# A change to a kernel

A Trainium2 kernel in Tile. Each change is traced through the code before it is run; then its result is given, and at the end why.

## The inputs

From the reference program:

~~~python
D_MODEL = 1024
BATCH = 1
SEQ = 512
DEPTH = 2
N_MIXERS = 2
EPS = 1e-6
NEG_INF = -1e30
HG_HEADS = 8
HG_DK = 128
HG_DV = D_MODEL // HG_HEADS
HG_CHUNK = 64
NSA_HEADS = 16
NSA_KV = 4
NSA_GROUP = NSA_HEADS // NSA_KV
NSA_HD = D_MODEL // NSA_HEADS
CMP_LEN = 32
CMP_STRIDE = 16
SEL_LEN = 64
SEL_TOPK = 16
WINDOW = 512
Q_BLOCK = 32
FORCED_SCORE = 1e4
D_FF = 2816
CONV_W = 3
DEPTH_2 = 1
FFN_RES_WEIGHT = 0.5
CONV_DIM = D_MODEL
CONV_K = 3
GLA_HEADS = 4
GLA_DK = D_MODEL // 2 // GLA_HEADS
GLA_DV = D_MODEL // GLA_HEADS
GLA_QK = GLA_HEADS * GLA_DK
GLA_V = GLA_HEADS * GLA_DV
GATE_RANK = 16
GATE_TAU = 16.0
CHUNK = 64
IN_SIZES = (CONV_DIM, CONV_DIM, CONV_DIM, GLA_QK, GLA_QK, GLA_V, GATE_RANK, GLA_V, D_MODEL, D_MODEL)
IN_COLS = sum(IN_SIZES)
SPLIT_POINTS = tuple(int(s) for s in np.cumsum(IN_SIZES)[:-1])
_drawn_inputs = setup_inputs
def setup_inputs(seed=0):
    out = dict(first_inputs(seed))
    for name, value in second_inputs(seed + 1).items():
        if name != "x":
            out[name + "_2"] = value
    return out
def setup_inputs(seed=0):
    import zlib
    import numpy as np
    out = dict(_drawn_inputs(seed))
    spreads = {}
    factors = {'norm_mix': 4.277,
     'norm_ffn': 4.864,
     'hg_gnorm': 8.0,
     'nsa_cmp_pe': 4.323,
     'ffn_conv_b': 7.454,
     'norm_ffn1_g_2': 5.104,
     'norm_mix_g_2': 2.9,
     'gate_b_2': 4.664,
     'gla_norm_g_2': 96.659,
     'norm_ffn2_g_2': 36.008,
     'final_norm_g_2': 20.286}
    for name, (base, spread) in spreads.items():
        noise = np.random.default_rng([zlib.crc32(name.encode()), seed]).standard_normal(out[name].shape)
        drawn = base * np.exp(spread * noise) if base else spread * noise
        out[name] = __import__('jax').numpy.asarray(drawn.astype(out[name].dtype))
    for name, factor in factors.items():
        out[name] = (out[name] * factor).astype(out[name].dtype)
    return out
~~~

## The kernel

This version passes the check below. Parts that the changes do not touch are left out, as marked.

~~~python
import heapq
from contextlib import ExitStack
import numpy as np
import concourse.bacc as bacc
import concourse.bass as bass
import concourse.tile as tile
from concourse import mybir
from concourse.bass_utils import run_bass_kernel_spmd
from concourse.masks import make_identity
F32 = mybir.dt.float32
F32R = mybir.dt.float32r
I32 = mybir.dt.int32
AF = mybir.ActivationFunctionType
OP = mybir.AluOpType
# ... lines 15 to 17 left out
KT = 8
DFF = 2816
FT = 22
EPS = 1e-6
# ... lines 22 to 27 stand in the diff
        self.done = False
class Weave:
    def __init__(self):
# ... lines 31 to 34 left out
    def spawn(self, gen, delay=0.0):
        task = Task(gen)
        self.n += 1
        heapq.heappush(self.q, (self.t + delay, self.n, task))
        return task
# ... lines 40 to 54 left out
    def wait(self, task):
        assert not self.busy
        while not task.done:
            self.t = max(self.t, self.q[0][0])
            self._step()
    def wait_in(self, task):
        while not task.done:
            yield 0.5
class Builder:
    def __init__(self, tc, I, out, ctx):
# ... lines 65 to 67 left out
        self.out = out
        self.wv = Weave()
        self.sb = ctx.enter_context(tc.tile_pool(name="sb", bufs=1))
# ... lines 71 to 76 stand in the diff
    def big(self, tag, dt=F32):
        return self.t([128, 8, 512], tag, 1, dt)
    def w2(self, dt=F32):
        return self.t([128, 512], "w2", W2_BUFS, dt)
    def pg(self, shape=None):
        self.nm += 1
        return self.ps.tile(shape or [128, 512], F32, name=f"pg_{self.nm}", tag="g", bufs=4)
    def pa(self, i, shape=None):
        self.nm += 1
        return self.ps.tile(shape or [128, 512], F32, name=f"pa{i}_{self.nm}", tag=f"a{i}", bufs=1)
# ... lines 87 to 94 left out
    def w_dma(self):
# ... lines 96 to 99 left out
        ap, r0, nk, c0, ncol = self.wb[i]
        raw = self.t([128, nk, ncol], "raw", RAW_BUFS)
        src = ap[r0 * 128:(r0 + nk) * 128, c0:c0 + ncol].rearrange("(k p) m -> p k m", p=128)
        self.nc.sync.dma_start(raw, src)
        self.w_raw[i] = raw
    def w_split(self, i, slow=True):
# ... lines 106 to 108 left out
        while i != self.w_split_i:
            yield 0.3
        _, _, nk, _, ncol = self.wb[i]
        raw = self.w_raw.pop(i)
# ... lines 113 to 125 stand in the diff
        self.w_dma()
        self.w_dma()
        for i in range(HL_BUFS):
            self.w_task[i] = self.wv.spawn(self.w_split(i))
    def w_get(self, want):
        i = self.w_use_i
        assert self.wb[i][1:] == want[1:] and str(self.wb[i][0]) == str(want[0]), (self.wb[i], want)
        self.w_use_i += 1
        self.wv.wait(self.w_task.pop(i))
        return self.w_hl.pop(i)
# ... lines 136 to 150 left out
        mm(o, wh, xh, start=first, stop=False)
        mm(o, wh, xl, start=False, stop=False)
        mm(o, wl, xh, start=False, stop=last)
    def fm(self, X, jobs, halves=False, kint=False, waits=()):
        xh, xl = X
        got = [(self.w_get(b), b, ev) for b, ev in jobs]
        parts = HALVES if halves else FULL
        for i, (lo, hi) in enumerate(parts):
            n = hi - lo
            if halves and i < len(waits):
                self.wv.wait(waits[i])
            for (h, l), b, ev in got:
                nk, ncol = b[2], b[4]
                mts = [(m, min(128, ncol - m * 128)) for m in range((ncol + 127) // 128)]
                groups = [mts] if kint else [[m] for m in mts]
                for grp in groups:
                    pss = [self.pg() for _ in grp]
                    for k in range(nk):
                        for (m, mw), p in zip(grp, pss):
                            c = slice(m * 128, m * 128 + mw)
                            self.mm3(p[:mw, :n], h[:, k, c], l[:, k, c], xh[:, k, lo:hi], xl[:, k, lo:hi],
                                     k == 0, k == nk - 1)
                            self.wv.pe(3 * n * 0.000424)
                    for (m, mw), p in zip(grp, pss):
                        ev(m, p, lo, hi)
                if i == len(parts) - 1:
                    self.w_done()
    def tm(self, X, jobs, halves=False, waits=()):
        xh, xl = X
        got = [(self.w_get(b), b, ev) for b, ev in jobs]
        order = [(j, t) for j in range(len(got)) for t in range(4)]
        if halves:
            order.sort(key=lambda a: (a[1] // 2, a[0]))
        for i, (j, t) in enumerate(order):
            if halves and i % (2 * len(got)) == 0 and i // (2 * len(got)) < len(waits):
                self.wv.wait(waits[i // (2 * len(got))])
            (h, l), b, ev = got[j]
            nk, n = b[2], b[4]
            p = self.pg()
            for k in range(nk):
                tk = slice(t * 128, t * 128 + 128)
                mm = self.nc.tensor.matmul
                mm(p[:, :n], xh[:, k, tk], h[:, k, :], start=k == 0, stop=False)
                mm(p[:, :n], xh[:, k, tk], l[:, k, :], start=False, stop=False)
                mm(p[:, :n], xl[:, k, tk], h[:, k, :], start=False, stop=k == nk - 1)
                self.wv.pe(3 * n * 0.000424)
            ev(t, p)
            if t == 3:
                self.w_done()
    def split(self, h, l, src, engine="act"):
        if engine == "act":
            self.nc.scalar.activation(h, src, AF.Copy)
        else:
            self.nc.vector.tensor_copy(h, src)
        self.nc.vector.tensor_tensor(l, src, h.bitcast(F32), op=OP.subtract)
    def norm_new(self, double=None):
        self.n_acc = self.w2()
        self.n_sq7 = self.w2()
        self.n_double = double
# ... lines 210 to 228 left out
    def norm_sum(self, lo, hi, ps, acc, sq7):
        mm = self.nc.tensor.matmul
        for j in range(lo // 128, hi // 128):
            c = slice(j * 128, j * 128 + 128)
            mm(ps[:, c], acc[:, c], self.ones, start=True, stop=False)
            mm(ps[:, c], sq7[:, c], self.ones, start=False, stop=True)
            self.wv.pe(0.43)
    def rstd(self, ps, lo, hi):
# ... lines 237 to 239 left out
        sums = ps.rearrange("p (j m) -> p j m", m=128)[:, a:b, 0]
        nc.scalar.activation(r[:, a:b], sums, AF.Sqrt, bias=self.eps, scale=1.0 / D)
        nc.vector.reciprocal(r[:, a:b], r[:, a:b])
        return r
    def bcast(self, ps, r, lo, hi):
        for j in range(lo // 128, hi // 128):
# ... lines 246 to 268 stand in the diff
            self.norm_sum(lo, hi, ps2, self.n_acc2, self.n_sq72)
        r = self.rstd(ps, lo, hi)
        if self.n_double is not None:
            a, b = lo // 128, hi // 128
            r2, t = self.t([128, 4], "rstd", 6), self.t([128, 4], "rstd", 6)
            nc.vector.tensor_tensor(t[:, a:b], r[:, a:b], r[:, a:b], op=OP.mult)
            nc.vector.tensor_tensor(t[:, a:b], t[:, a:b], ps2.rearrange("p (j m) -> p j m", m=128)[:, a:b, 0],
                                    op=OP.mult)
# ... lines 277 to 301 stand in the diff
        make_identity(nc, self.ident)
        self.ones = self.t([128, 128], "ones")
# ... lines 304 to 306 left out
    def params(self):
# ... lines 308 to 310 left out
        groups = [
            [("c", 8), ("norm_mix", 16), ("hg_lb", 16), ("hg_gnorm", 1), ("norm_ffn", 16), ("final_norm", 8)],
# ... lines 313 to 321 left out
        for gi, g in enumerate(groups):
            n = sum(m for _, m in g)
            st = self.t([128, 128], "pst", 1)
# ... lines 325 to 338 left out
    def P(self, name, off=0, n=8):
        c = self.pcol[name] + off
        return self.PT[:, c:c + n]
# ... lines 342 to 366 left out
    def ada_mac(self, acc, w, k, first):
# ... lines 368 to 370 left out
        else:
            nc.vector.scalar_tensor_tensor(acc, w, self.cact[:, k:k + 1], acc, op0=OP.mult, op1=OP.add)
    def ada_first_load(self):
        self.ada0 = []
        src = self.I["ada_w"][0].rearrange("(k p) m -> p k m", p=128)
        for i, j in enumerate((2, 3, 0, 1)):
            w = self.big(f"b{i}")
            for k in (0, 4):
                self.nc.sync.dma_start(w[:, k:k + 4], src[:, k:k + 4, j * 512:j * 512 + 512])
            self.ada0.append((j, w))
    def ada_first(self):
        self.mod = self.t([128, 96], "mod")
        for i, (j, w) in enumerate(self.ada0):
            acc = self.w2()
# ... lines 385 to 391 stand in the diff
        def load():
            if todo:
                j, k = todo.pop(0)
                w = self.w2()
                self.nc.scalar.dma_start(w, src[:, k, j * 512:j * 512 + 512])
                tiles.append(w)
        load()
        load()
        yield 6.0
        for j in js:
            acc = self.w2()
            for k in range(KT):
# ... lines 404 to 410 stand in the diff
        c = layer * 48 + which * 8
        return self.mod[:, c:c + 8]
    def gs(self, name, layer, which):
        t = self.t([128, 8], "gs", 3)
        self.nc.vector.scalar_tensor_tensor(t, self.m(layer, which), 1.0, self.P(name, layer * 8),
                                            op0=OP.add, op1=OP.mult)
        return t
    def resid(self, first_mt, scale, norm):
        nc = self.nc
        def ev(m, p, lo, hi):
            mt = first_mt + m
            x = self.x[:, mt, lo:hi]
            sc = scale if isinstance(scale, float) else scale[:, mt:mt + 1]
            if scale == 1.0 and isinstance(scale, float):
                nc.vector.tensor_tensor(x, p[:, :hi - lo], x, op=OP.add)
            else:
                nc.vector.scalar_tensor_tensor(x, p[:, :hi - lo], sc, x, op0=OP.mult, op1=OP.add)
            if norm:
                self.norm_add(mt, lo, hi)
        return ev
    def out_proj(self, X, blocks, scale, norm=True, after_half=None, kint_first=True, nhalf=2):
        nb = len(blocks)
        nf = nb - nhalf if norm else nb
        for i in range(nf):
            self.fm(X, [(blocks[i], self.resid(i * 2, scale, norm))], kint=kint_first and i == 0)
        if not norm:
            return
        jobs = [(blocks[i], self.resid(i * 2, scale, norm)) for i in range(nf, nb)]
        b, base = jobs[-1]
        def ev(m, p, lo, hi):
            base(m, p, lo, hi)
            if m == 1:
# ... lines 443 to 460 stand in the diff
        self.hg_mask = {}
        masks = self.t([128, 8, 128], "hmask", 1, I32)
        for m in (0, 1, 2, 4, 8, 16, 32, 64):
# ... lines 464 to 466 left out
            else:
# ... lines 468 to 471 left out
                nc.gpsimd.affine_select(v[:, :, 1, :], v[:, :, 1, :], pattern=[[-2 * m, nb], [0, m]],
                                        compare_op=OP.is_ge, fill=0.0, base=0, channel_multiplier=1)
                nc.gpsimd.affine_select(v[:, :, 1, :], v[:, :, 1, :], pattern=[[2 * m, nb], [0, m]],
                                        compare_op=OP.is_ge, fill=0.0, base=m - 1, channel_multiplier=-1)
                src = f
# ... lines 477 to 483 stand in the diff
        for a in range(2):
            base = par * 6 + a * 3
            sl = lambda i: B[i // 8][:, i % 8, :]
            st.append(dict(h=pair * 2 + a, q=sl(base), k=sl(base + 1), f=sl(base + 2),
                           g=sl(12 + a * 2), sc=sl(13 + a * 2)))
        ch = lambda ap: ap.rearrange("p (c t) -> p c t", t=128)
        def scores(s, a, m):
            p = self.pa(a, [128, 4, 128])
# ... lines 492 to 496 left out
        for a, s in enumerate(st):
            nc.gpsimd.memset(s["sc"], 0.0)
        for a, s in enumerate(st):
            scores(s, a, 0)
        for a, s in enumerate(st):
# ... lines 502 to 504 left out
        yield 1.2
        m = 1
# ... lines 507 to 513 stand in the diff
                qv = s["q"].rearrange("p (b h m) -> p b h m", h=2, m=m)
                kv = s["k"].rearrange("p (b h m) -> p b h m", h=2, m=m)
# ... lines 516 to 518 left out
                                        T[:, :, 1:2].to_broadcast([128, nb, m]), op=OP.mult)
                T2 = s["g"][:, s["off"]:s["off"] + nb]
# ... lines 521 to 527 stand in the diff
            pt = self.pa(a)
            for c in range(3):
                nc.tensor.transpose(pt[:, c * 128:c * 128 + 128], s["k"][:, c * 128:c * 128 + 128], self.ident)
                self.wv.pe(0.11)
            kt = s["f"]
            nc.scalar.activation(kt[:, :384], pt[:, :384], AF.Copy)
            yield 0.5
            pk = self.pa(2)
            for c in range(3):
                mm(pk[:, c * 128:c * 128 + 128], kt[:, c * 128:c * 128 + 128], v[:, c, h * 128:h * 128 + 128],
                   start=True, stop=True)
                self.wv.pe(0.22)
            S_ = self.w2().rearrange("p (c d) -> p c d", d=128)
            nc.vector.tensor_copy(S_[:, 0], pk[:, 0:128])
            for c in (1, 2):
                nc.vector.scalar_tensor_tensor(S_[:, c], S_[:, c - 1], s["T"][:, c:c + 1],
                                               pk[:, c * 128:c * 128 + 128], op0=OP.mult, op1=OP.add)
            yield 0.8
            po = self.pa(3)
            for c in range(4):
                cc = slice(c * 128, c * 128 + 128)
                mm(po[:, cc], v[:, c, h * 128:h * 128 + 128], s["sc"][:, cc], start=True, stop=c == 0)
                self.wv.pe(0.22)
# ... lines 551 to 557 stand in the diff
            pr = self.pa(2)
            for j in range(4):
# ... lines 560 to 563 left out
        yield 0.5
        for a, s in enumerate(st):
            r = s["r"]
            nc.scalar.activation(r, r, AF.Sqrt, bias=self.eps, scale=1.0 / 128)
            nc.vector.reciprocal(r, r)
        yield 0.8
        for a, s in enumerate(st):
# ... lines 571 to 578 stand in the diff
        blk = lambda c: (w, 0, 8, c, 256)
        v = self.t([128, 4, 1024], "b0")
        o = self.big("b1")
        B = [self.big("b2"), self.big("b3")]
        def ev_v(i):
# ... lines 584 to 634 stand in the diff
        out = []
        for a, b in self.ROUNDS:
            for t in range(a, b, 2):
                out += [(up, 0, 8, t * 128, 256), (up, 0, 8, DFF + t * 128, 256)]
            out += [(down, a, b - a, i * 256, 256) for i in range(4)]
        return out
    def ffn(self, X, waits, up, down, scale, after, conv=None):
        nc = self.nc
# ... lines 643 to 648 stand in the diff
                edge = {}
                def ev_a(m, p, lo, hi):
                    n = hi - lo
                    f = t + m
                    if (m, 0) not in act:
                        act[m, 0] = self.w2()
                        if conv is not None:
                            act[m, 1] = self.w2()
                    s_ = act[m, 0]
                    if conv is None:
                        nc.scalar.activation(s_[:, lo:hi], p[:, :n], AF.Silu)
# ... lines 660 to 662 left out
                    nc.scalar.activation(c[:, lo:hi], p[:, :n], AF.Identity, scale=w(2), bias=cb[:, f:f + 1])
                    for j, d in ((1, 1), (0, 2)):
                        nc.vector.scalar_tensor_tensor(c[:, lo + d:hi], p[:, :n - d], w(j), c[:, lo + d:hi],
                                                       op0=OP.mult, op1=OP.add)
                    if lo:
                        e = edge[m]
                        nc.vector.scalar_tensor_tensor(c[:, lo:lo + 2], e, w(0), c[:, lo:lo + 2],
                                                       op0=OP.mult, op1=OP.add)
                        nc.vector.scalar_tensor_tensor(c[:, lo:lo + 1], e[:, 1:2], w(1), c[:, lo:lo + 1],
                                                       op0=OP.mult, op1=OP.add)
# ... lines 673 to 675 left out
                    nc.scalar.activation(s_[:, lo:hi], c[:, lo:hi], AF.Silu)
                def ev_v(m, p, lo, hi):
                    s_ = act[m, 0]
                    f = t - a + m
                    nc.vector.tensor_tensor(s_[:, lo:hi], s_[:, lo:hi], p[:, :hi - lo], op=OP.mult)
# ... lines 681 to 689 stand in the diff
    def nsa_tables(self):
        nc = self.nc
        self.E = self.w2()
        nc.gpsimd.iota(self.E, pattern=[[-1, 512]], base=384, channel_multiplier=1,
                       allow_small_or_imprecise_dtypes=True)
        nc.gpsimd.affine_select(self.E, self.E, pattern=[[-1, 512]], compare_op=OP.is_ge, fill=1e33,
                                base=384, channel_multiplier=1)
        self.Ec = self.t([128, 4, 32], "Ec")
        nc.gpsimd.iota(self.Ec, pattern=[[128, 4], [-16, 32]], base=0, channel_multiplier=1,
                       allow_small_or_imprecise_dtypes=True)
        nc.vector.tensor_scalar(self.Ec, self.Ec, -15.5, None, op0=OP.add)
        nc.gpsimd.affine_select(self.Ec, self.Ec, pattern=[[128, 4], [-16, 32]], compare_op=OP.is_ge,
                                fill=1e33, base=-31, channel_multiplier=1)
# ... lines 703 to 708 left out
        nc.gpsimd.affine_select(self.tm0, self.tm0, pattern=[[0, 1]], compare_op=OP.is_ge, fill=0.0,
                                base=-31, channel_multiplier=1)
# ... lines 711 to 715 left out
        for c in range(2):
# ... lines 717 to 722 left out
            w2 = small[:64, c * 128:c * 128 + 64]
# ... lines 724 to 728 left out
            pt = self.t([128, 32], f"cpe_{c}")
# ... lines 730 to 766 left out
    def nsa(self, X, waits):
        nc, mm, wv = self.nc, self.nc.tensor.matmul, self.wv
        w = self.I["nsa_w_in"][0]
        blk = lambda c: (w, 0, 8, c, 48 if c == 2560 else 256)
# ... lines 771 to 778 left out
        def ev_v(br):
            def ev(t, p):
                pv = p[:, :256].rearrange("p (g d) -> p g d", g=4)
                nc.scalar.activation(V[:, br, t, :, 0:64], pv, AF.Copy)
                nc.vector.tensor_tensor(V[:, br, t, :, 64:128], pv, V[:, br, t, :, 0:64].bitcast(F32),
                                        op=OP.subtract)
            return ev
        def ev_gate(m, p, lo, hi):
            gf = self.w2()
            nc.scalar.activation(gf[:48], p[:48], AF.Sigmoid)
            pt = self.pa(0)
# ... lines 790 to 795 left out
        def ev_c(c):
            def ev(m, p, lo, hi):
                pv = p.rearrange("p (n l) -> p n l", l=16)
                for e in range(2):
                    r = slice(e * 64, e * 64 + 64)
                    g = m * 2 + e
                    uv = U[:, c, g].rearrange("p (n l) -> p n l", l=16)
                    pe = self.cpe[c][r]
                    nc.vector.tensor_tensor(uv[0:64], pv[r], pe[:, None, 0:16].to_broadcast([64, 32, 16]), op=OP.add)
                    nc.vector.tensor_tensor(uv[64:128, 0:31], pv[r, 1:32],
                                            pe[:, None, 16:32].to_broadcast([64, 31, 16]), op=OP.add)
            return ev
        def ev_k(br):
            def ev(m, p, lo, hi):
                e0, e1 = m * 2, m * 2 + 1
                tmp = self.w2(F32R)
                nc.scalar.activation(K[0:64, br, e0], p[0:64], AF.Copy)
                nc.vector.tensor_tensor(K[64:128, br, e0], p[0:64], K[0:64, br, e0].bitcast(F32), op=OP.subtract)
                nc.scalar.activation(tmp[64:128], p[64:128], AF.Copy)
                nc.vector.tensor_tensor(K[64:128, br, e1], p[64:128], tmp[64:128].bitcast(F32), op=OP.subtract)
                nc.vector.tensor_copy(K[0:64, br, e1], tmp[64:128])
            return ev
        def ev_q(i):
            def ev(m, p, lo, hi):
                nc.scalar.activation(Q[:, i * 2 + m, :], p, AF.Copy, scale=-0.125)
            return ev
        nc.gpsimd.memset(U[64:128, :, :, 496:512], 0.0)
        self.tm(X, [(blk(1792), ev_v(0)), (blk(2304), ev_v(1))], halves=True, waits=waits)
        self.fm(X, [(blk(2560), ev_gate)])
        self.fm(X, [(blk(1024), ev_c(0))])
        self.fm(X, [(blk(1280), ev_c(1))])
        comp = wv.spawn(self.nsa_compress(U, kcp, vcr), 1.5)
        self.fm(X, [(blk(1536), ev_k(0))])
        self.fm(X, [(blk(2048), ev_k(1))])
        for i in range(4):
            self.w_hold = i == 3
# ... lines 832 to 837 stand in the diff
        b3 = self.big("b3", F32R)
        PTB = [[b3[:, (b * 2 + i) * 2:(b * 2 + i) * 2 + 2, :].rearrange("p a (j t) -> p (a j) t", j=2)
# ... lines 840 to 845 left out
        def pack(h):
# ... lines 847 to 851 left out
            nc.scalar.activation(A[r], src, AF.Copy)
# ... lines 853 to 857 left out
        def cmp_scores(g):
            st = scr[1][:, 1280:1792]
# ... lines 860 to 892 left out
        def cmp_fin(g, z):
# ... lines 894 to 897 left out
            ph, pl = self.w2(F32R), self.w2(F32R)
# ... lines 899 to 905 left out
        NT, P_, po = {}, {}, {}
        def qk(u):
# ... lines 908 to 915 left out
            pa = []
# ... lines 917 to 946 left out
        def tr(u):
            pa = P_.pop(u)
# ... lines 949 to 975 left out
        def pv(u):
# ... lines 977 to 988 left out
            if br == 1:
                ph, pl = cmpP[g]
# ... lines 991 to 1001 left out
        st = cmp_scores(0)
# ... lines 1003 to 1006 left out
        pend = {}
# ... lines 1008 to 1023 left out
        oh, ol = self.big("hTh", F32R), self.big("hTl", F32R)
# ... lines 1025 to 1044 left out
        self.wg = [(I["w_out_gla_2"][0], 0, 8, i * 256, 256) for i in range(4)]
        self.wo = [(I["w_o_2"][0], 0, 8, i * 256, 256) for i in range(4)]
# ... lines 1047 to 1070 left out
    def gla_core(self, h, q, k, glr, v, o):
        nc, mm, wv = self.nc, self.nc.tensor.matmul, self.wv
# ... lines 1073 to 1078 left out
        nc.scalar.activation(z, p, AF.Identity, bias=self.P("gate_b_2", h, 1))
        nc.scalar.activation(e, z, AF.Abs)
        nc.scalar.activation(e, e, AF.Exp, scale=-1.0)
        nc.scalar.activation(e, e, AF.Ln, bias=self.one)
# ... lines 1083 to 1090 left out
        nc.scalar.activation(E2, E2, AF.Exp, scale=-1.0)
# ... lines 1092 to 1122 left out
        pt = self.pa(0)
# ... lines 1124 to 1130 left out
        for c in range(3):
            if c == 0:
                pk = self.pa(1)
            elif c == 2:
                pk = self.pa(0)
# ... lines 1136 to 1144 left out
        for dv in range(2):
            po = self.pa(2 + dv)
# ... lines 1147 to 1167 left out
        pb = self.pa(0)
# ... lines 1169 to 1174 left out
    def hybrid(self, X, waits, after):
        nc, mm, wv = self.nc, self.nc.tensor.matmul, self.wv
        H = self.HY
        w = self.I["w_in_2"][0]
        blk = lambda c, n=256: (w, 0, 8, c, n)
# ... lines 1180 to 1183 left out
        def ev_v(i):
            def ev(t, p):
                nc.scalar.activation(v[:, t, i * 256:i * 256 + 256], p[:, :256], AF.Copy)
            return ev
        self.tm(X, [(blk(H["v"] + i * 256), ev_v(i)) for i in range(2)], halves=True, waits=waits)
        for i in (2, 3):
            self.tm(X, [(blk(H["v"] + i * 256), ev_v(i))])
        glr = self.w2()
        def ev_lr(m, p, lo, hi):
            nc.scalar.activation(glr[:16], p[:16], AF.Copy)
        self.fm(X, [(blk(H["lr"], 16), ev_lr)])
        def ev_cp(slot, sc):
            def ev(m, p, lo, hi):
                nc.scalar.activation(qk[:, slot + m, :], p, AF.Copy, scale=sc)
            return ev
        for i in range(2):
            self.fm(X, [(blk(H["q"] + i * 256), ev_cp(i * 2, 128 ** -0.5))])
            self.fm(X, [(blk(H["k"] + i * 256), ev_cp(4 + i * 2, 1.0))])
# ... lines 1202 to 1207 stand in the diff
                nc.scalar.activation(R[:, i * 2 + m, :], p, AF.Silu)
            return ev
        for i in range(4):
            self.fm(X, [(blk(H["r"] + i * 256), ev_r(i))])
        wv.wait(core)
# ... lines 1213 to 1218 stand in the diff
            u = {}
            def ev_cc(m, p, lo, hi):
                u[m] = self.w2()
                nc.scalar.activation(u[m], p, AF.Copy)
            def ev_cu(m, p, lo, hi):
                f = i * 2 + m
                nc.vector.tensor_tensor(u[m], u[m], p, op=OP.mult)
                y = self.w2()
                nc.scalar.activation(y, u[m], AF.Copy, scale=cw(2, f))
                for j, d in ((1, 1), (0, 2)):
                    nc.vector.scalar_tensor_tensor(y[:, d:], u[m][:, :S - d], cw(j, f), y[:, d:],
                                                   op0=OP.mult, op1=OP.add)
                u[m] = y
            def ev_cb(m, p, lo, hi):
                f = i * 2 + m
                nc.vector.tensor_tensor(u[m], u[m], p, op=OP.mult)
# ... lines 1235 to 1240 stand in the diff
                nc.scalar.activation(M1[:, i * 2 + m, :], p, AF.Sigmoid)
            def ev_c(m, p, lo, hi):
                f = i * 2 + m
# ... lines 1244 to 1249 stand in the diff
                nc.scalar.activation(SB[:, i * 2 + m, :], p, AF.Sigmoid)
            self.fm(X, [(blk(H["gb"] + i * 256), ev_gb)])
        gh, gl = self.big("hTh", F32R), self.big("hTl", F32R)
# ... lines 1253 to 1258 stand in the diff
                t = self.w2()
                nc.vector.tensor_tensor(t, SB[:, f, :], p, op=OP.mult)
# ... lines 1261 to 1266 stand in the diff
        g = self.P("final_norm_g_2")
        ps = self.pa(0)
        yield 0.9
        self.norm_sum(lo, hi, ps, self.n_acc, self.n_sq7)
        r = self.rstd(ps, lo, hi)
        yield 0.5
        dst = self.out[0].rearrange("(j p) d -> p j d", p=128)
        for k in range(KT):
            x = self.x[:, k, lo:hi]
            nc.vector.tensor_scalar(x, x, g[:, k:k + 1], None, op0=OP.mult)
        for j in range(lo // 128, hi // 128):
            for i in range(2):
                p = self.pa(1 + i, [128, 4, 128])
# ... lines 1280 to 1282 left out
                nc.scalar.activation(ot[:, j, i * 512:i * 512 + 512], p.rearrange("p k t -> p (k t)"), AF.Copy,
                                     scale=r[:, j:j + 1])
            nc.sync.dma_start(dst[:, j, :], ot[:, j, :])
            yield 0.3
    def blocks(self):
# ... lines 1288 to 1296 stand in the diff
        out += self.ffn_blocks(I["ffn_w_up"][0], I["ffn_w_down"][0])
        w = I["nsa_w_in"][0]
# ... lines 1299 to 1306 left out
    def conv_ffn(self, X, waits, layer, after):
        I = self.I
        cw = self.P("ffn_conv_w", layer * 66, 66)
        cb = self.P("ffn_conv_b", layer * 22, 22)
        self.ffn(X, waits, I["ffn_w_up"][layer], I["ffn_w_down"][layer], self.m(layer, 5), after, (cw, cb))
# ... lines 1312 to 1319 left out
    def x_in(self, xt):
        nc = self.nc
        for k in range(KT):
# ... lines 1323 to 1327 left out
    def dump(self):
        nc = self.nc
        ot = self.t([128, 4, 1024], "hTl")
        for k in range(KT):
            p = self.pg([128, 4, 128])
            for j in range(4):
                nc.tensor.transpose(p[:, j, :], self.x[:, k, j * 128:j * 128 + 128], self.ident)
            nc.vector.tensor_copy(ot[:, :, k * 128:k * 128 + 128], p)
# ... lines 1336 to 1341 stand in the diff
        self.w_init(self.blocks())
        self.w_start()
        self.x_in(xt)
# ... lines 1345 to 1360 stand in the diff
        def begin1():
            wv.wait(t1)
# ... lines 1363 to 1370 stand in the diff
            return self.dump()
        I = self.I
        def begin2():
            gg = self.t([128, 8], "gs", 3)
# ... lines 1375 to 1381 stand in the diff
            return self.dump()
        begin, st = self.norm_to(self.P("norm_mix_g_2"))
# ... lines 1384 to 1395 stand in the diff
            def after(lo, hi):
                tasks.append(wv.spawn(self.final_half(lo, hi, ot)))
            return after
        self.ffn(st2["X"], st2["tasks"], I["ffn2_w_gu_2"][0], I["ffn2_w_down_2"][0], 0.5, begin_out)
        for t in tasks:
            wv.wait(t)
# ... lines 1402 to 1417 left out
~~~

## The check

Each version is built for the chip and then run in the instruction-level simulator with its race detector on. The run must end, and the outputs must be finite and agree with the reference within bounds. A version can fail by a data race, a semaphore race, a deadlock, NaN or inf, wrong values, a read of memory that it has not written, or a refusal by the build. The simulator fills memory that was never written with NaN and refuses most reads of bytes that still belong to an earlier tile. Tile gives a tile its slot at its first write; tiles of one tag take their slots in the order in which the code first writes them, while other ready work may be reordered; a deadlock over slots is found when the kernel is built. The race detector takes semaphore waits and drains, with what follows from them, as order. Queue order serves between TensorE's matmuls and transposes, except in the row-tile case below; on another engine it does not order a compute instruction's write after an earlier compute instruction's read, whatever the distance. It also counts as data races, when nothing orders them, two engines on one PSUM bank and 32-partition quadrant, reads included; two matmuls from different row tiles of one tiling mode into one bank and quadrant; and two Pool instructions in which different Q7 cores both read or both write the same 16 partitions, the cores being counted from each operand's start partition. A wait on an engine's compute instruction covers its earlier compute instructions. Most reads of SBUF or PSUM bytes last written under another tensor's name are refused, padding included.

## Change 1, to the kernel above

~~~diff
--- before.py
+++ after.py
@@ -22,6 +22,9 @@
 HALVES = ((0, 256), (256, 512))
 FULL = ((0, 512),)
 RAW_BUFS, HL_BUFS, W2_BUFS = 2, 3, 10
+HG_D1, HG_D2 = 0.8, 2.0
+NORM_D1, NORM_D2, NORM_STEP = 1.6, 1.0, 0.5
+MARKS = None
 class Task:
     def __init__(self, gen):
         self.gen = gen
@@ -71,6 +74,10 @@
         self.ps = ctx.enter_context(tc.tile_pool(name="ps", bufs=1, space=bass.MemoryType.PSUM))
         ctx.enter_context(tc.manual_schedule())
         self.nm = 0
+    def mark(self, name):
+        if MARKS is not None:
+            n = self.nc.get_next_instruction_name()
+            MARKS.append((int("".join(c for c in str(n) if c.isdigit())), name))
     def t(self, shape, tag, bufs=1, dt=F32):
         self.nm += 1
         return self.sb.tile(shape, dt, name=f"{tag}_{self.nm}", tag=tag, bufs=bufs)
@@ -113,13 +120,13 @@
         h = self.t([128, nk, ncol], "wh", HL_BUFS, F32R)
         l = self.t([128, nk, ncol], "wl", HL_BUFS, F32R)
         self.w_hl[i] = (h, l)
-        step = max(1, 1024 // ncol)
+        step = max(1, 512 // ncol)
         for k in range(0, nk, step):
             e = min(nk, k + step)
             nc.scalar.activation(h[:, k:e], raw[:, k:e], AF.Copy)
             nc.vector.tensor_tensor(l[:, k:e], raw[:, k:e], h[:, k:e].bitcast(F32), op=OP.subtract)
             if slow:
-                yield 2.0
+                yield 1.4
         self.w_split_i += 1
         self.w_dma()
     def w_start(self):
@@ -246,23 +253,35 @@
             self.nc.tensor.matmul(ps[:, j * 128:j * 128 + 128], r[:, j:j + 1].to_broadcast([128, 128]),
                                   self.ident, start=True, stop=True)
             self.wv.pe(0.22)
-    def norm_out(self, X, k, lo, hi, ps, gs, sh):
-        nc = self.nc
-        t1 = self.w2()
-        xh, xl = X[0][:, k, lo:hi], X[1][:, k, lo:hi]
-        nc.vector.scalar_tensor_tensor(t1[:, lo:hi], self.x[:, k, lo:hi], gs[:, k:k + 1], ps[:, lo:hi],
-                                       op0=OP.mult, op1=OP.mult)
-        if sh is None:
-            nc.scalar.activation(xh, t1[:, lo:hi], AF.Copy)
-            nc.vector.tensor_tensor(xl, t1[:, lo:hi], xh.bitcast(F32), op=OP.subtract)
-        else:
-            nc.scalar.activation(xh, t1[:, lo:hi], AF.Identity, bias=sh[:, k:k + 1])
-            nc.vector.scalar_tensor_tensor(xl, t1[:, lo:hi], sh[:, k:k + 1], xh.bitcast(F32),
-                                           op0=OP.add, op1=OP.subtract)
-    def norm_half(self, X, lo, hi, gs, sh=None):
-        nc = self.nc
+    def norm_outs(self, X, lo, hi, steps):
+        nc = self.nc
+        pend = None
+        for k in range(KT + 1):
+            if k < KT:
+                gs, ps, sh = steps(k)
+                t1 = self.w2()
+                xh = X[0][:, k, lo:hi]
+                nc.vector.scalar_tensor_tensor(t1[:, lo:hi], self.x[:, k, lo:hi], gs[:, k:k + 1], ps[:, lo:hi],
+                                               op0=OP.mult, op1=OP.mult)
+                if sh is None:
+                    nc.scalar.activation(xh, t1[:, lo:hi], AF.Copy)
+                else:
+                    nc.scalar.activation(xh, t1[:, lo:hi], AF.Identity, bias=sh[:, k:k + 1])
+            if pend is not None:
+                pk, pt, psh = pend
+                xl, ph = X[1][:, pk, lo:hi], X[0][:, pk, lo:hi].bitcast(F32)
+                if psh is None:
+                    nc.vector.tensor_tensor(xl, pt[:, lo:hi], ph, op=OP.subtract)
+                else:
+                    nc.vector.scalar_tensor_tensor(xl, pt[:, lo:hi], psh[:, pk:pk + 1], ph,
+                                                   op0=OP.add, op1=OP.subtract)
+                yield NORM_STEP
+            if k < KT:
+                pend = (k, t1, sh)
+    def norm_half(self, X, lo, hi, gs, sh=None, prev=None):
+        nc = self.nc
+        yield NORM_D1
         ps = self.pa(0)
-        yield 0.9
         self.norm_sum(lo, hi, ps, self.n_acc, self.n_sq7)
         if self.n_double is not None:
             ps2 = self.pa(1)
@@ -277,25 +296,25 @@
             nc.scalar.activation(t[:, a:b], t[:, a:b], AF.Sqrt, bias=self.eps, scale=1.0 / D)
             nc.vector.reciprocal(t[:, a:b], t[:, a:b])
             nc.vector.tensor_tensor(r2[:, a:b], t[:, a:b], r[:, a:b], op=OP.mult)
-        yield 0.8
-        pb = self.pa(0)
+        yield NORM_D2
+        if prev is not None:
+            yield from self.wv.wait_in(prev)
+        pb = self.pa(2)
         if self.n_double is None:
             self.bcast(pb, r, lo, hi)
         else:
-            pb2 = self.pa(1)
+            pb2 = self.pa(3)
             self.bcast(pb2, r2, lo, hi)
             self.bcast(pb, r, lo, hi)
-        for k in range(KT):
-            if self.n_double is None:
-                self.norm_out(X, k, lo, hi, pb, gs, sh)
-            else:
+        double = self.n_double
+        yield from self.norm_outs(X, lo, hi, lambda k: (gs, pb if double is None else pb2, sh))
+        if double is not None:
+            for k in range(KT):
                 x = self.x[:, k, lo:hi]
-                self.norm_out(X, k, lo, hi, pb2, gs, sh)
-                nc.vector.scalar_tensor_tensor(x, x, self.n_double[:, k:k + 1], pb[:, lo:hi],
-                                               op0=OP.mult, op1=OP.mult)
-        yield 0.0
-    def norm_tiles(self):
-        return self.big("hTh", F32R), self.big("hTl", F32R)
+                nc.vector.scalar_tensor_tensor(x, x, double[:, k:k + 1], pb[:, lo:hi], op0=OP.mult, op1=OP.mult)
+                yield NORM_STEP
+    def norm_tiles(self, tags):
+        return self.big(tags[0], F32R), self.big(tags[1], F32R)
     def consts(self):
         nc = self.nc
         self.ident = self.t([128, 128], "ident")
@@ -385,7 +404,7 @@
             for k in range(KT):
                 self.ada_mac(acc, w[:, k, :], k, k == 0)
             self.ada_cols(0, j, acc, i % 2)
-    def ada_rest(self, layer, js, pai):
+    def ada_rest(self, layer, js, pai, pace):
         src = self.I["ada_w"][layer].rearrange("(k p) m -> p k m", p=128)
         todo = [(j, k) for j in js for k in range(KT)]
         tiles = []
@@ -404,7 +423,7 @@
                 w = tiles.pop(0)
                 self.ada_mac(acc, w, k, k == 0)
                 load()
-                yield 1.0
+                yield pace
             self.ada_cols(layer, j, acc, pai)
             yield 0.5
     def m(self, layer, which, k=None):
@@ -443,18 +462,19 @@
                 after_half(lo, hi)
         jobs[-1] = (b, ev)
         self.fm(X, jobs, halves=True)
-    def norm_to(self, gs, sh=None, double=None):
+    def norm_to(self, gs, sh=None, double=None, tags=("hTh", "hTl")):
         st = {}
         def begin():
             self.norm_new(double)
-            st["X"], after, st["tasks"] = self.next_norm(gs, sh)
+            st["X"], after, st["tasks"] = self.next_norm(gs, sh, tags)
             return after
         return begin, st
-    def next_norm(self, gs, sh=None):
-        X = self.norm_tiles()
+    def next_norm(self, gs, sh=None, tags=("hTh", "hTl")):
+        X = self.norm_tiles(tags)
         tasks = []
         def after(lo, hi):
-            tasks.append(self.wv.spawn(self.norm_half(X, lo, hi, gs, sh)))
+            prev = tasks[-1] if tasks else None
+            tasks.append(self.wv.spawn(self.norm_half(X, lo, hi, gs, sh, prev)))
         return X, after, tasks
     def hg_masks(self):
         nc = self.nc
@@ -477,7 +497,7 @@
             mi = masks[:, len(self.hg_mask), :]
             nc.vector.tensor_copy(mi, src)
             self.hg_mask[m] = mi[:, None, :].to_broadcast([128, 4, 128])
-    def hg_core(self, pair, v, o, B, done):
+    def hg_core(self, pair, v, o, B, done, gated, gain):
         nc, mm = self.nc, self.nc.tensor.matmul
         par = pair % 2
         st = []
@@ -507,7 +527,7 @@
         while m < 128:
             for a, s in enumerate(st):
                 scores(s, a, m)
-            yield 0.6
+            yield HG_D1
             for a, s in enumerate(st):
                 nb = 512 // (2 * m)
                 T = s["T"].rearrange("p (b h) -> p b h", h=2)
@@ -521,7 +541,7 @@
                 s["off"] += nb
                 nc.vector.tensor_tensor(T2, T[:, :, 0], T[:, :, 1], op=OP.mult)
                 s["T"] = T2
-            yield 1.6
+            yield HG_D2
             m *= 2
         for a, s in enumerate(st):
             h = s["h"]
@@ -551,7 +571,7 @@
                 if c:
                     mm(po[:, cc], S_[:, c - 1], s["q"][:, cc], start=False, stop=True)
                     self.wv.pe(0.22)
-            nc.scalar.activation(o[:, h, :], po, AF.Copy)
+            nc.scalar.activation(s["g"], po, AF.Copy)
             sq = s["k"]
             nc.scalar.activation(sq, po, AF.Square)
             yield 1.4
@@ -571,8 +591,12 @@
             h = s["h"]
             pb = self.pa(a)
             self.bcast(pb, s["r"], 0, 512)
-            nc.vector.tensor_tensor(o[:, h, :], o[:, h, :], pb, op=OP.mult)
-        done[pair] = True
+            if h in gated:
+                nc.vector.tensor_tensor(s["g"], s["g"], pb, op=OP.mult)
+                nc.vector.scalar_tensor_tensor(o[:, h, :], o[:, h, :], gain, s["g"], op0=OP.mult, op1=OP.mult)
+            else:
+                nc.vector.tensor_tensor(o[:, h, :], s["g"], pb, op=OP.mult)
+                done.add(h)
     def hgrn(self, X, waits):
         nc = self.nc
         w = self.I["hg_w_in"][0]
@@ -584,51 +608,59 @@
             def ev(t, p):
                 nc.scalar.activation(v[:, t, i * 256:i * 256 + 256], p[:, :256], AF.Copy)
             return ev
-        self.tm(X, [(blk(2048), ev_v(0)), (blk(2304), ev_v(1))], halves=True, waits=waits)
-        for i in (2, 3):
-            self.tm(X, [(blk(2048 + i * 256), ev_v(i))])
-        done = {}
+        done, gated = set(), set()
+        gain = self.P("hg_gnorm", 0, 1)
         tasks = []
         sl = lambda i: B[i // 8][:, i % 8, :]
-        for pair in range(4):
+        def pair_qf(pair, first=False):
             if pair >= 2:
                 self.wv.wait(tasks[pair - 2])
             base = (pair % 2) * 6
             def ev_q(m, p, lo, hi):
-                nc.scalar.activation(sl(base + m * 3), p, AF.Copy)
+                nc.scalar.activation(sl(base + m * 3)[:, lo:hi], p[:, :hi - lo], AF.Copy)
             def ev_f(m, p, lo, hi):
                 h = pair * 2 + m
-                f, k = sl(base + m * 3 + 2), sl(base + m * 3 + 1)
-                nc.scalar.activation(f, p, AF.Sigmoid)
-                nc.scalar.activation(k, p, AF.Sigmoid, scale=-1.0)
+                f, k = sl(base + m * 3 + 2)[:, lo:hi], sl(base + m * 3 + 1)[:, lo:hi]
+                nc.scalar.activation(f, p[:, :hi - lo], AF.Sigmoid)
+                nc.scalar.activation(k, p[:, :hi - lo], AF.Sigmoid, scale=-1.0)
                 nc.vector.tensor_scalar(f, f, self.lb1[:, h:h + 1], self.lb[:, h:h + 1], op0=OP.mult, op1=OP.add)
                 nc.vector.tensor_scalar(k, k, self.lb1[:, h:h + 1], None, op0=OP.mult)
-            self.fm(X, [(blk(pair * 256), ev_q)])
-            self.fm(X, [(blk(1024 + pair * 256), ev_f)])
+            self.fm(X, [(blk(pair * 256), ev_q), (blk(1024 + pair * 256), ev_f)], halves=first, kint=first,
+                    waits=waits)
             prev = tasks[-1] if tasks else None
-            def core(pair=pair, prev=prev):
+            def core():
                 if prev is not None:
                     yield from self.wv.wait_in(prev)
-                yield from self.hg_core(pair, v, o, B, done)
+                yield from self.hg_core(pair, v, o, B, done, gated, gain)
             tasks.append(self.wv.spawn(core(), 1.0))
-        gain = self.P("hg_gnorm", 0, 1)
-        sg = {}
+        pair_qf(0, True)
+        pair_qf(1)
+        self.mark('  hg-v')
         for i in range(4):
-            if i == 1:
-                for t in tasks:
-                    self.wv.wait(t)
-            def ev_g(m, p, lo, hi):
-                s_ = self.w2()
-                nc.scalar.activation(s_, p, AF.Silu)
-                sg[i * 2 + m] = s_
-            self.fm(X, [(blk(3072 + i * 256), ev_g)])
-            if i == 1:
-                oh, ol = self.big("b2", F32R), self.big("b3", F32R)
-            if i >= 1:
-                for h in sorted(sg):
-                    oo = o[:, h, :]
-                    nc.vector.scalar_tensor_tensor(oo, oo, gain, sg.pop(h), op0=OP.mult, op1=OP.mult)
-                    self.split(oh[:, h, :], ol[:, h, :], oo)
+            self.tm(X, [(blk(2048 + i * 256), ev_v(i))])
+        self.mark('  hg-qf2')
+        pair_qf(2)
+        pair_qf(3)
+        self.mark('  hg-g')
+        def ev_g(i):
+            def ev(m, p, lo, hi):
+                h = i * 2 + m
+                if h in done:
+                    s_ = self.w2()
+                    nc.scalar.activation(s_, p, AF.Silu)
+                    nc.vector.scalar_tensor_tensor(o[:, h, :], o[:, h, :], gain, s_, op0=OP.mult, op1=OP.mult)
+                else:
+                    gated.add(h)
+                    nc.scalar.activation(o[:, h, :], p, AF.Silu)
+            return ev
+        for i in range(4):
+            self.fm(X, [(blk(3072 + i * 256), ev_g(i))])
+        self.mark('  hg-tail')
+        for t in tasks:
+            self.wv.wait(t)
+        oh, ol = self.big("hTh", F32R), self.big("hTl", F32R)
+        for h in range(8):
+            self.split(oh[:, h, :], ol[:, h, :], o[:, h, :])
         return oh, ol
     ROUNDS = ((0, 6), (6, 14), (14, 22))
     def ffn_blocks(self, up, down):
@@ -643,6 +675,7 @@
         if conv is not None:
             cw, cb = conv
         for r, (a, b) in enumerate(self.ROUNDS):
+            self.mark('  up%d' % r)
             mh, ml = self.big("b0", F32R), self.big("b1", F32R)
             for t in range(a, b, 2):
                 act = {}
@@ -681,9 +714,10 @@
                     self.split(mh[:, f, lo:hi], ml[:, f, lo:hi], s_[:, lo:hi])
                 first = r == 0 and t == a
                 self.fm(X, [((up, 0, 8, t * 128, 256), ev_a), ((up, 0, 8, DFF + t * 128, 256), ev_v)],
-                        halves=first, waits=waits)
+                        halves=first, kint=first, waits=waits)
             if r == len(self.ROUNDS) - 1:
                 after = after()
+            self.mark('  dn%d' % r)
             self.out_proj((mh, ml), [(down, a, b - a, i * 256, 256) for i in range(4)], scale,
                           norm=r == len(self.ROUNDS) - 1, after_half=after)
     NSA_COLS = (1792, 2304, 2560, 1024, 1280, 1536, 2048, 0, 256, 512, 768)
@@ -832,6 +866,7 @@
             self.fm(X, [(blk(i * 256), ev_q(i))])
         wv.wait(comp)
         scr = [self.t([128, 2048], tag, HL_BUFS) for tag in ("wh", "wl")]
+        self.mark('nsa-att')
         ring = [self.big("hTh", F32R), self.big("hTl", F32R)]
         slot = lambda i: ring[i // 8][:, i % 8, :]
         PTA = [[slot(12 + b * 2 + i).rearrange("p (j t) -> p j t", j=2) for i in range(2)] for b in range(2)]
@@ -1202,6 +1237,7 @@
         def cores():
             for h in range(4):
                 yield from self.gla_core(h, qk[:, h, :], qk[:, 4 + h, :], glr, v, o)
+        self.mark('hy-r')
         core = wv.spawn(cores(), 1.0)
         def ev_r(i):
             def ev(m, p, lo, hi):
@@ -1213,6 +1249,7 @@
         G = o
         for k in range(KT):
             nc.gpsimd.tensor_tensor(G[:, k, :], G[:, k, :], R[:, k, :], op=OP.mult)
+        self.mark('hy-conv')
         ch, cl = self.big("b0", F32R), self.big("b2", F32R)
         cw = lambda j, f: self.P("conv_w_2", j * 8 + f, 1)
         for i in range(4):
@@ -1235,6 +1272,7 @@
                 self.split(ch[:, f, :], cl[:, f, :], u[m])
             for n, ev in (("cc", ev_cc), ("cu", ev_cu), ("cb", ev_cb)):
                 self.fm(X, [(blk(H[n] + i * 256), ev)])
+        self.mark('hy-ga')
         M1 = self.big("b3")
         for i in range(4):
             def ev_ga(m, p, lo, hi):
@@ -1244,6 +1282,7 @@
                 nc.vector.tensor_tensor(M1[:, f, :], M1[:, f, :], p, op=OP.mult)
             self.fm(X, [(blk(H["ga"] + i * 256), ev_ga)])
             self.fm((ch, cl), [(self.wc[i], ev_c)])
+        self.mark('hy-gb')
         SB = self.big("b0")
         for i in range(4):
             def ev_gb(m, p, lo, hi):
@@ -1253,6 +1292,7 @@
         for k in range(KT):
             self.split(gh[:, k, :], gl[:, k, :], G[:, k, :])
         mh, ml = self.big("b1", F32R), self.big("b2", F32R)
+        self.mark('hy-wg')
         for i in range(4):
             def ev_g(m, p, lo, hi):
                 f = i * 2 + m
@@ -1261,6 +1301,7 @@
                 nc.vector.tensor_tensor(t, t, M1[:, f, :], op=OP.add)
                 self.split(mh[:, f, :], ml[:, f, :], t)
             self.fm((gh, gl), [(self.wg[i], ev_g)], kint=i == 0)
+        self.mark('hy-wo')
         self.out_proj((mh, ml), self.wo, 1.0, after_half=after())
     def final_half(self, lo, hi, ot):
         nc = self.nc
@@ -1288,9 +1329,8 @@
         I = self.I
         out = []
         w = I["hg_w_in"][0]
-        out += [(w, 0, 8, 2048 + i * 256, 256) for i in range(4)]
-        for i in range(4):
-            out += [(w, 0, 8, i * 256, 256), (w, 0, 8, 1024 + i * 256, 256)]
+        qf = lambda i: [(w, 0, 8, i * 256, 256), (w, 0, 8, 1024 + i * 256, 256)]
+        out += qf(0) + qf(1) + [(w, 0, 8, 2048 + i * 256, 256) for i in range(4)] + qf(2) + qf(3)
         out += [(w, 0, 8, 3072 + i * 256, 256) for i in range(4)]
         self.hg_out = [(I["hg_w_out"][0], 0, 8, i * 256, 256) for i in range(4)]
         out += self.hg_out
@@ -1336,6 +1376,7 @@
         nc.sync.dma_start(self.out[0].rearrange("(j p) d -> p j d", p=128), ot)
     def build(self, stop=99):
         nc, wv = self.nc, self.wv
+        self.mark('pro')
         self.consts()
         xt = self.load_x()
         self.ada_first_load()
@@ -1345,16 +1386,19 @@
         self.params()
         self.ada_first()
         self.hg_masks()
-        wv.spawn(self.ada_rest(0, (4, 5, 6, 7, 8, 9, 10, 11), 3))
+        wv.spawn(self.ada_rest(0, (4, 5, 6, 7, 8, 9, 10, 11), 3, 3.0))
         X, after, tasks = self.next_norm(self.gs("norm_mix", 0, 1), self.m(0, 0))
         for lo, hi in HALVES:
             after(lo, hi)
+        self.mark('hg')
         oX = self.hgrn(X, tasks)
-        begin, st = self.norm_to(self.gs("norm_ffn", 0, 4), self.m(0, 3))
+        self.mark('hgout')
+        begin, st = self.norm_to(self.gs("norm_ffn", 0, 4), self.m(0, 3), tags=("b2", "b3"))
         self.out_proj(oX, self.hg_out, self.m(0, 2), after_half=begin())
         if stop == 1:
             return self.dump()
-        t1 = wv.spawn(self.ada_rest(1, range(12), 3))
+        self.mark('ffn0')
+        t1 = wv.spawn(self.ada_rest(1, range(12), 3, 2.7))
         if stop == 2:
             self.conv_ffn(st["X"], st["tasks"], 0, lambda: (self.norm_new(), lambda lo, hi: None)[1])
             return self.dump()
@@ -1363,8 +1407,10 @@
             b1, self.st1 = self.norm_to(self.gs("norm_mix", 1, 1), self.m(1, 0))
             return b1()
         self.conv_ffn(st["X"], st["tasks"], 0, begin1)
+        self.mark('nsa')
         self.nsa_tables()
         oX = self.nsa(self.st1["X"], self.st1["tasks"])
+        self.mark('nsa-out')
         begin, st = self.norm_to(self.gs("norm_ffn", 1, 4), self.m(1, 3))
         self.out_proj(oX, self.nsa_out, self.m(1, 2), after_half=begin())
         if stop == 3:
@@ -1375,7 +1421,9 @@
             nc.vector.tensor_tensor(gg, self.P("final_norm"), self.P("norm_ffn1_g_2"), op=OP.mult)
             b2, self.st2 = self.norm_to(gg, double=self.P("final_norm"))
             return b2()
+        self.mark('ffn1')
         self.conv_ffn(st["X"], st["tasks"], 1, begin2)
+        self.mark('sw1')
         if stop == 4:
             for t in self.st2["tasks"]:
                 wv.wait(t)
@@ -1384,12 +1432,14 @@
         self.ffn(self.st2["X"], self.st2["tasks"], I["ffn1_w_gu_2"][0], I["ffn1_w_down_2"][0], 0.5, begin)
         if stop == 5:
             return self.dump()
+        self.mark('hy')
         self.gla_consts()
         begin, st2 = self.norm_to(self.P("norm_ffn2_g_2"))
         self.hybrid(st["X"], st["tasks"], begin)
         if stop == 6:
             return self.dump()
         tasks = []
+        self.mark('sw2')
         def begin_out():
             self.norm_new()
             ot = self.t([128, 4, 1024], "hTh")
~~~

### Trace

1. Hunks in order.
- New constants and `mark`, which emits nothing while `MARKS` is None.
- `w_split`: step 4 becomes 2 for ncol 256; tags wh, wl, raw.
- `norm_outs` replaces `norm_out`; xl lags xh by one k; tag w2.
- `norm_half`: broadcast moves from a0/a1 to a2/a3, waits on `prev`, yields inside the k loop.
- `norm_tiles`, `norm_to`, `next_norm`: tags as argument.
- `ada_rest`: `pace` 3.0 and 2.7 instead of 1.0; still `pai` 3.
- `hg_core`: po goes to `s["g"]`; gating through `gated`/`done`.
- `hgrn` and `blocks`: order qf0, qf1, v, qf2, qf3, g; oh/ol on hTh/hTl.
- `ffn`: `kint=first`.
- `build`: the FFN0 norm output goes to b2/b3.

2. Weight order. `blocks` gives columns 0, 1024, 256, 1280, 2048..2816, 512, 1536, 768, 1792, 3072.. . `hgrn` asks for pair 0, pair 1, four v blocks, pairs 2 and 3, four g blocks. The two lists agree, so the `w_get` assert holds. Each `fm` now holds two blocks against `HL_BUFS` 3. `kint` takes 2 pg tiles per group against `bufs=4`.

3. `w_split`. nk 8, ncol 256: k = 0, 2, 4, 6, four yields of 1.4, so 5.6 clock units instead of 4.0. ncol 48 gives step 10, clipped by `e = min(nk, k + step)`. All rows are written.

4. How the weave clock moves. `self.wv.pe(3 * n * 0.000424)` adds 0.651 at n=512 and 0.326 at n=256. A full `fm` job is 2×8×0.651 = 10.4. A `tm` job is 4×8×0.326 = 10.4. `pe` and `_step` are left out; the delays only make sense if tasks are stepped as this clock passes them, and the counts below assume so.

5. Who writes `v` before `hg_core` reads it? Before the change all four v blocks preceded every core. Now `pair_qf(0, True)` ends with `self.wv.spawn(core(), 1.0)`, `prev` is None for pair 0, and nothing makes the core wait for v. Call the spawn time T0.
- Main stream: `pair_qf(1)` takes 20.8, to T0+20.8. Then `tm(blk(2048), ev_v(0))` writes `v[:, t, 0:256]` at T0+23.4, 26.0, 28.6 and 31.2 for t = 0..3, later if `w_get` waits.
- Core 0: starts at 1.0; `yield 1.2` gives 2.2. The loop runs m = 1, 2, ..., 64, seven trips of 0.8+2.0 = 19.6, giving 21.8. Score matmuls add clock inside `scores` (left out): 16 calls of 4 matmuls, about 14 at the 0.22 rate used for other 128-column fp32 matmuls.
- That PE time delays the main stream as well. Whether it also adds to the core's own time depends on when the yield delay starts counting. If it does, the core reaches its tail near 21.8+14 = 36, while the main stream reaches v block 0 at 20.8+14 = 35 plus 2.6 per t. If it does not, the core arrives near 22, earlier still.

6. First read of v. After 3 transposes (0.33) and `yield 0.5`, the core issues `mm(pk[...], kt[...], v[:, c, h * 128:h * 128 + 128])` for c = 0, 1, 2 with h = 0 without a yield between them. In the later estimate this falls near T0+36.6. The writes of `ev_v(0)` fall near 37.4 (t=0), 40.0 (t=1) and 42.6 (t=2). The read of c=2 is thus traced about 6 units before its writer, and in the earlier estimate more than 15 before. `HG_D2` rose from 1.6 to 2.0 and `HG_D1` from 0.6 to 0.8, adding 4.2 in all, which does not cover the 10.4 of the block. Tile orders a read after writers already traced; a write traced later is ordered after the read. So the matmul reads columns 0:128 of `v` before `ev_v(0)` has filled them. The `po` loop 0.8 later reads c = 3 as well, written last of all.

7. What those bytes hold. `v = self.t([128, 4, 1024], "b0")` shares its tag with the first `ada_first_load` tile, `self.big("b0")`, 16 KiB per partition each, filled by DMA. The unwritten parts of v therefore still hold that earlier tile's adaLN weights, under another name. The simulator refuses such a read. If no v write has been traced at all, the tile has no slot yet and the build could object instead.

8. Can something delay core 0? `w_get` calls `self.wv.wait(self.w_task.pop(i))`, which advances the clock and steps all tasks, the core included, while the main stream stands still. This moves v later relative to the core. With three wh/wl slots and two held by `pair_qf(1)`, block 2048 can be split during it, so the stall is small but never negative. `wait_in(prev)` covers only pair 1 onward. Core 1 starts after core 0 and needs block 2304, written 10.4 after block 2048, by which time it is still in its 19.6 loop.

9. `hg_core` tail. `s["g"]` holds the T2 products; `s["T"]` is last read by the `S_` scan before `activation(s["g"], po, AF.Copy)`, and Tile orders that write after the read. Slots 12 and 14 are separate per head. The `gated` test and `done.add(h)` sit in one stretch with no yield, and `ev_g` takes the opposite branch, so each head is gated exactly once. `bcast` calls `pe` before the test, not after it.

10. PSUM tags. a0..a3 plus 4 g slots stay at 8 banks. `pb = self.pa(2)` lives across yields; the second half takes a2 only after `wait_in(prev)`, and `ps = self.pa(0)` is now taken after its yield and consumed by `rstd` at once. In the double case `pb2` on a3 lives about 4.5 units and `ada_rest` also uses a3. The double norm comes in ffn1, after `begin1` ran `wv.wait(t1)`, so layer 1's task is finished. Layer 0's task lasts 6 + 8×(24+0.5) = 202 units, and `self.m(0, 3)`, `gs("norm_ffn", 0, 4)` and `m(0, 2)` are read after `hgrn` with no wait. `hgrn` has 16 jobs of 10.4 = 167, plus core PE time near 70 and the norm waits, so above 202. The margin is modest and comes after step 6 in any case.

11. Tags of large tiles. oh/ol take hTh/hTl after the last `fm` on X. The new X on b2/b3 is first written in `norm_half`, after all cores were awaited. `ffn` uses b0/b1 for mh/ml, and the next norm returns to hTh/hTl once oX is consumed. No slot cycle arises.

12. w2 pressure. `norm_outs` keeps two t1 tiles live, plus n_acc, n_sq7, and about four `ada_rest` tiles: 8 of 10, and 10 with the double accumulators but no `ada_rest`. Tight; a slot deadlock is possible but not shown by the printed lines.

13. Weighing. The early read of `v` by core 0 is fixed at trace time, so it does not depend on engine timing, and it comes first in program order. Its size rests on the left-out `pe` amounts in `scores`, yet both readings in step 5 place the read ahead of the write. The slot pressure and the `ada_rest` margin rank below it. The forecast is a refused read of b0 bytes still owned by the ada weight tile.

Verdict before the run: it reads memory that it has not written, or goes out of bounds (chance of passing: 24 in 100).

### Result

The version read memory that it had not written, or went out of bounds.

~~~text
RuntimeError: Attempt to read data for sbuf tensor b0_66_332 (id: 53) accessed memory that's potentially conflicting with
  - b0_8_77 (line 83, 
~~~

## Trying a fix

Steps 5 to 7 found this fault: `b0_66_332` is a tile of tag `b0`, here `v`, and `b0_8_77` is the earlier `ada_first_load` tile. The message is cut there. A repair must hold each pair's `pk` matmuls until all four `t` of its own `v` block are traced; the new weight order can stay.

~~~diff
--- before.py
+++ after.py
@@ -498,5 +498,5 @@
             nc.vector.tensor_copy(mi, src)
             self.hg_mask[m] = mi[:, None, :].to_broadcast([128, 4, 128])
-    def hg_core(self, pair, v, o, B, done, gated, gain):
+    def hg_core(self, pair, v, o, B, done, gated, gain, ready):
         nc, mm = self.nc, self.nc.tensor.matmul
         par = pair % 2
@@ -544,4 +544,6 @@
             yield HG_D2
             m *= 2
+        while pair not in ready:
+            yield 0.5
         for a, s in enumerate(st):
             h = s["h"]
@@ -608,6 +610,8 @@
             def ev(t, p):
                 nc.scalar.activation(v[:, t, i * 256:i * 256 + 256], p[:, :256], AF.Copy)
+                if t == 3:
+                    ready.add(i)
             return ev
-        done, gated = set(), set()
+        done, gated, ready = set(), set(), set()
         gain = self.P("hg_gnorm", 0, 1)
         tasks = []
@@ -632,5 +636,5 @@
                 if prev is not None:
                     yield from self.wv.wait_in(prev)
-                yield from self.hg_core(pair, v, o, B, done, gated, gain)
+                yield from self.hg_core(pair, v, o, B, done, gated, gain, ready)
             tasks.append(self.wv.spawn(core(), 1.0))
         pair_qf(0, True)
~~~

Heads 2·pair and 2·pair+1 read exactly columns of `v` block `pair`, so `ready` puts every such read after its four writers, and Tile orders them. The wait holds no `a2` or `S_` tile. The main stream waits for core 0 only in `pair_qf(2)`, after all v blocks, so no circular wait arises. A hidden fault in `w2` slots, at most about 9 of 10 by the printed lines, or in the adaLN pacing remains the main risk. Chance of passing: 84 in 100.

The patched version passed the check.

The run confirms that the `ready` test gives `v` its missing order in the simulator; the patched version was not run on a chip. It cures the fault and keeps the new weight order, giving up the overlap of a core's tail with its own `v` block. Spawning each `core()` only after its own `v` block is traced would also serve, with less overlap. "A repair must hold each pair's `pk` matmuls until all four `t`" asks too much: `pk` reads only c = 0, 1, 2, and c = 3 is first read by `po`. "The main stream waits for core 0 only in `pair_qf(2)`" is false: `for t in tasks:` waits again. The `w2` count rests partly on left-out lines.

## Why change 1 failed

Tile orders a read only after writes already traced, and the check refuses most reads of bytes that still belong to an earlier tile, this matmul's included. In the original kernel all four `v` blocks were traced before the first core was spawned. By the code a chip would be harmed too (not run): it would multiply stale bytes as values for pair 0.

The trace in hindsight. Steps 5 to 7 decided it and reached the real cause. They rested on the left-out `pe`, `_step` and `scores`; the 14 units and step 10's "near 70" were guesses.

False:
- Step 2, "Each `fm` now holds two blocks": the g calls hold one.
- Step 10, `pb2` "lives about 4.5 units": its last read follows 3.0 of yields, 3.9 with the 4×0.22 of the two `bcast` calls.
- Step 12, "10 with the double accumulators but no `ada_rest`": the tiles it lists sum to 2+2+2 = 6.

Settled: the build did not object, as step 7 thought possible, and no slot deadlock arose. The patched version keeps the `w2` use and the `ada_rest` pace, so neither failed there, where the added wait also shifts the trace order.

To carry over. When a change spawns a consumer generator ahead of the code that fills its input tile, check that something forces the writes to be traced before the first read, such as a wait on the producer or the order of the calls. Yield delays alone may happen to give that order, but they do not guarantee it.
